# A change to a kernel

A Trainium2 kernel in raw Bass. Each change is traced through the code before it is run; then its result is given, and at the end why.

## The inputs

From the reference program:

~~~python
D_MODEL = 1024
BATCH = 1
SEQ = 512
DEPTH = 4
CHUNK = 64
N_META = 16
N_MIXERS = 3
N_POOL_LAYERS = (DEPTH + 2) // 3
N_DIFF_LAYERS = (DEPTH + 1) // 3
N_CONV_LAYERS = DEPTH // 3
POOL_WINDOWS = (2, 4, 8, 16)
POOL_GROUP = D_MODEL // len(POOL_WINDOWS)
DA_HEADS = 8
DA_HEAD_DIM = D_MODEL // (2 * DA_HEADS)
Q_BLOCK = 128
REL_BUCKETS = 32
REL_MAX_DIST = 128
CONV_WIDTH = 31
FFN_HIDDEN = ((8 * D_MODEL + 3 * 256 - 1) // (3 * 256)) * 256
RMS_EPS = 1e-6
LN_EPS = 1e-5
SUBLN_EPS = 1e-5
kernel_name = 'hybrid_pool_diffattn_conformer_trunk'
_drawn_inputs = setup_inputs
def setup_inputs(seed: int = 0) -> dict:
    key = jax.random.key(seed)
    ks = jax.random.split(key, 32)
    D, F = D_MODEL, FFN_HIDDEN
    return {
        'x': _normal(ks[0], (BATCH, SEQ, D), 1.0),
        'meta_tokens': _normal(ks[1], (N_META, D), 1.0),
        'norm_mix_g': 1.0 + _normal(ks[2], (DEPTH, D), 0.05),
        'norm_ffn_g': 1.0 + _normal(ks[3], (DEPTH, D), 0.05),
        'final_norm_g': 1.0 + _normal(ks[4], (D,), 0.05),
        'rel_bias_table': _normal(ks[5], (REL_BUCKETS, DA_HEADS), 0.5),
        'pool_w': _normal(ks[6], (N_POOL_LAYERS, len(POOL_WINDOWS), POOL_GROUP, POOL_GROUP), POOL_GROUP ** -0.5),
        'pool_b': _normal(ks[7], (N_POOL_LAYERS, D), 0.02),
        'pool_scale': 0.5 + _normal(ks[8], (N_POOL_LAYERS, D), 0.05),
        'attn_w_qkv': _normal(ks[9], (N_DIFF_LAYERS, D, 3 * D), D ** -0.5),
        'attn_w_o': _normal(ks[10], (N_DIFF_LAYERS, D, D), D ** -0.5),
        'attn_lambda_q1': _normal(ks[11], (N_DIFF_LAYERS, DA_HEAD_DIM), 0.1),
        'attn_lambda_k1': _normal(ks[12], (N_DIFF_LAYERS, DA_HEAD_DIM), 0.1),
        'attn_lambda_q2': _normal(ks[13], (N_DIFF_LAYERS, DA_HEAD_DIM), 0.1),
        'attn_lambda_k2': _normal(ks[14], (N_DIFF_LAYERS, DA_HEAD_DIM), 0.1),
        'attn_subln_g': 1.0 + _normal(ks[15], (N_DIFF_LAYERS, 2 * DA_HEAD_DIM), 0.05),
        'conv_w_in': _normal(ks[16], (N_CONV_LAYERS, D, 2 * D), D ** -0.5),
        'conv_b_in': _normal(ks[17], (N_CONV_LAYERS, 2 * D), 0.02),
        'conv_dw_w': _normal(ks[18], (N_CONV_LAYERS, CONV_WIDTH, D), CONV_WIDTH ** -0.5),
        'conv_dw_b': _normal(ks[19], (N_CONV_LAYERS, D), 0.02),
        'conv_ln_g': 1.0 + _normal(ks[20], (N_CONV_LAYERS, D), 0.05),
        'conv_ln_b': _normal(ks[21], (N_CONV_LAYERS, D), 0.02),
        'conv_w_out': _normal(ks[22], (N_CONV_LAYERS, D, D), D ** -0.5),
        'conv_b_out': _normal(ks[23], (N_CONV_LAYERS, D), 0.02),
        'ffn_w_gate': _normal(ks[24], (DEPTH, D, F), D ** -0.5),
        'ffn_w_up': _normal(ks[25], (DEPTH, D, F), D ** -0.5),
        'ffn_w_down': _normal(ks[26], (DEPTH, F, D), F ** -0.5),
    }
def setup_inputs(seed=0):
    import zlib
    import numpy as np
    out = dict(_drawn_inputs(seed))
    spreads = {}
    factors = {'conv_b_in': 6.062, 'conv_dw_b': 3.624, 'conv_ln_b': 6.416, 'conv_b_out': 4.35}
    for name, (base, spread) in spreads.items():
        noise = np.random.default_rng([zlib.crc32(name.encode()), seed]).standard_normal(out[name].shape)
        drawn = base * np.exp(spread * noise) if base else spread * noise
        out[name] = __import__('jax').numpy.asarray(drawn.astype(out[name].dtype))
    for name, factor in factors.items():
        out[name] = (out[name] * factor).astype(out[name].dtype)
    return out
~~~

## The kernel

This version passes the check below. Parts that the changes do not touch are left out, as marked.

~~~python
import math
from contextlib import ExitStack
import numpy as np
import concourse.bass as bass
from concourse import mybir
F32 = mybir.dt.float32
F32R = mybir.dt.float32r
I32 = mybir.dt.int32
ALU = mybir.AluOpType
ACT = mybir.ActivationFunctionType
ds = bass.ds
P = 128
D = 1024
SEQ = 512
META = 16
TOK = META + SEQ
HALF = TOK // 2
# ... lines 18 to 20 left out
HEADS = 8
HEAD_DIM = 64
# ... lines 23 to 35 left out
TILE_ROWS = (P, P, P, TOK - LAST - OVER - P, LAST)
# ... lines 37 to 42 left out
QT = SEQ // P
# ... lines 44 to 60 left out
LATE_HEADS = 2
# ... lines 62 to 109 left out
            phase(f"down{layer}", [LAST_F * P] * NB)
    first["down3"] = len(cols)
    cols.extend([SLOT] * LAST_F)
    return cols, first
def pairs_done(first, t):
    return FFN_PAIRS * sum(t >= first[f"down{layer}"] for layer in range(4))
class Placer:
    def __init__(self, nc, offset, end):
        self.nc, self.offset, self.end = nc, offset, end
    def __call__(self, name, shape, dt=F32):
        tensor = self.nc.alloc_sbuf_tensor_at(name, shape, dt, offset=self.offset)
        self.offset += -(-4 * int(np.prod(shape[1:])) // 32) * 32
        assert self.offset <= self.end, (name, self.offset - self.end)
        return tensor
class Memory:
    def __init__(self, nc, ctx):
        words = nc.sbuf_bytes_remaining // 4 - 16
        base = -(-nc.sbuf_base // 32) * 32
        end = nc.sbuf_base + 4 * words
        ctx.enter_context(nc.sbuf_tensor("arena", [P, words], F32))
        new = Placer(nc, base, end)
        self.h = new("h", [P, NB * TOK])
        self.y_hi = new("y_hi", [P, NB * TOK], F32R)
        self.y_lo = new("y_lo", [P, NB * TOK], F32R)
        self.w_raw = new("w_raw", [P, SLOTS, SLOT])
# ... lines 135 to 144 stand in the diff
        self.tok_t = new("tok_t", [P, 8])
        self.row_parts = new("row_parts", [P, 2 * QT])
        self.lam_s = new("lam_s", [P, 8])
        self.neg_lam = self.lam_s[:, 4:5]
        self.sub_gain = self.lam_s[:, 5:6]
        self.pool_bs = new("pool_bs", [P, 2, NB])
        keep = new.offset
        new = Placer(nc, keep, end)
        self.z_hi = new("z_hi", [P, TILES, D], F32R)
        z_lo_at = new.offset
        self.z_lo = new("z_lo", [P, TILES, D], F32R)
        self.bands = new("bands", [P, 4, BANDS], F32R)
        self.x_square = new("x_square", [P, NB * TOK])
        self.lam_rows = new("lam_rows", [P, 4, HEAD_DIM])
        self.lam_prod = new("lam_prod", [P, HEAD_DIM])
        self.table = new("table", [HEADS, BUCKETS])
        self.rel = new("rel", [HEADS, REL_PITCH])
        self.vec_rows = new("vec_rows", [ROWS, D])
        self.x_rows = new("x_rows", [P, TILES, D])
        new = Placer(nc, z_lo_at, z_lo_at + 4 * TILES * D)
        self.bands_raw = new("bands_raw", [P, 4, LOW0])
        new = Placer(nc, keep, z_lo_at)
        self.row_squares = new("row_squares", [P, TILES, D])
        new = Placer(nc, keep, end)
        self.hid_hi = new("hid_hi", [P, NB * TOK], F32R)
        self.hid_lo = new("hid_lo", [P, NB * TOK], F32R)
        t_at = new.offset
        self.t_hi = new("t_hi", [P, PRODUCTS, 4, HALF], F32R)
        t_lo_at = new.offset
        self.t_lo = new("t_lo", [P, PRODUCTS, 4, HALF], F32R)
        mix_at = new.offset
# ... lines 176 to 179 left out
        new = Placer(nc, keep + 4 * 4 * TOK, keep + 4 * 8 * TOK)
        self.x_low = new("x_low", [P, 4 * TOK])
        new = Placer(nc, keep + 4 * 12 * TOK, keep + 4 * 16 * TOK)
        self.x_high = new("x_high", [P, 4 * TOK])
        new = Placer(nc, mix_at, end)
        self.gate4 = new("gate4", [P, 4, HALF])
        self.up4 = new("up4", [P, 4, HALF])
        new = Placer(nc, keep, end)
# ... lines 188 to 190 left out
        self.k = new("k", [P, TOK])
        self.v = new("v", [P, TOK])
        self.q_hi = new("q_hi", [P, TOK], F32R)
        self.q_lo = new("q_lo", [P, TOK], F32R)
        self.k_hi = new("k_hi", [P, TOK], F32R)
        self.k_lo = new("k_lo", [P, TOK], F32R)
        self.v_hi = new("v_hi", [P, 5, P], F32R)
        self.v_lo = new("v_lo", [P, 5, P], F32R)
        self.wt_hi = new("wt_hi", [P, QT - 1, QT * P], F32R)
        self.wt_lo = new("wt_lo", [P, QT - 1, QT * P], F32R)
        self.wtm_hi = new("wtm_hi", [META, 5, P], F32R)
        self.wtm_lo = new("wtm_lo", [META, 5, P], F32R)
        self.scores = new("scores", [P, 2, TOK])
        self.weights0 = new("weights0", [P, TOK])
        self.weights1 = new("weights1", [P, TOK])
        self.weights_meta = new("weights_meta", [P, P])
        self.o_raw = new("o_raw", [P, TOK])
        self.o_sq = self.sumsq
        self.o_diag = self.square
        row_maxima = new("row_maxima", [P, 8])
        self.row_max, self.row_max1, self.neg_max = (row_maxima[:, 2 * n:2 * n + 2] for n in range(3))
        row_sums = new("row_sums", [P, 16])
        self.row_sum, self.row_eps = row_sums[:, 0:10], row_sums[:, 10:15]
        self.row_ratio = row_maxima[:, 6:7]
        self.o_x = new("o_x", [P, 5])
# ... lines 216 to 223 stand in the diff
        self.cv_sig = new("cv_sig", [P, TOK])
        self.cv_u = new("cv_u", [P, UPAD + TOK])
        self.cv_odd = new("cv_odd", [P, TOK])
        self.cv = new("cv", [P, NB * TOK])
        self.cv_sum = new("cv_sum", [P, TOK])
        self.cv_mean = new("cv_mean", [P, TOK])
        self.cv_square = new("cv_square", [P, NB * TOK])
        self.u_hi = new("u_hi", [P, 2, UPAD + TOK], F32R)
        self.u_lo = new("u_lo", [P, 2, UPAD + TOK], F32R)
        self.vec_hi = new("vec_hi", [P, NB * ROWS], F32R)
        self.vec_lo = new("vec_lo", [P, NB * ROWS], F32R)
        conv_at = new.offset
        self.cv_hi = new("cv_hi", [P, NB * TOK], F32R)
        self.cv_lo = new("cv_lo", [P, NB * TOK], F32R)
        new = Placer(nc, conv_at, new.offset)
        self.tap_hi = new("tap_hi", [P, 2, TENSOR_TAPS, P], F32R)
        self.tap_lo = new("tap_lo", [P, 2, TENSOR_TAPS, P], F32R)
        new = Placer(nc, t_at, t_lo_at)
        self.out_rows = new("out_rows", [P, QT, D])
        self.gain_rows = new("gain_rows", [P, D])
        self.out_squares = new("out_squares", [P, D])
class Semaphores:
    def __init__(self, sem):
        self.vec_in = sem("vec_in")
        self.lam_in = sem("lam_in")
# ... lines 249 to 300 left out
        self.turned = sem("turned")
# ... lines 302 to 307 left out
        self.o_diagonal = sem("o_diagonal")
# ... lines 309 to 350 left out
def wait(eng, sem, value):
    if not (isinstance(value, int) and value <= 0):
# ... lines 353 to 359 left out
def turn_number(h, what):
    if isinstance(h, int) and h == 1:
        return {"v": 0, "w01": 1, "w2": 2}[what]
    if isinstance(h, int) and h == HEADS + 1:
        return 6 * h - 9 + {"w3": 0, "sums": 1, "o": 2}[what]
    return h * 6 + ({"w3": 0, "v": 1, "sums": 2, "w01": 3, "o": 4, "w2": 5}[what] - 9)
def split_number(h, what):
    if isinstance(h, int) and h == 1:
# ... lines 368 to 374 left out
def trunk(nc, a, out):
# ... lines 376 to 378 left out
    with ctx:
# ... lines 380 to 383 left out
        ps = ctx.enter_context(nc.psum_tensor("ps", [P, 8, 512], F32))
# ... lines 385 to 418 left out
        def _(sp):
# ... lines 420 to 435 left out
            def load(off, i, per, src, at_col, width):
                slot = off % SLOTS
                sp.dma_start(m.w_raw[:, slot, at_col:at_col + width].rearrange("p (k c) -> p k c", k=src.shape[1]),
# ... lines 439 to 463 left out
            def load_ffn(layer):
                wg, wu, wd = (a[name][layer] for name in ("ffn_w_gate", "ffn_w_up", "ffn_w_down"))
                part0, down0 = first[f"part{layer}"], first[f"down{layer}"]
                def load_product_pair(i, q):
                    f0 = HEAD_F + 2 * q
                    for slot, (w, f) in enumerate(((wg, f0 + 1), (wg, f0), (wu, f0 + 1), (wu, f0))):
# ... lines 470 to 474 left out
                def load_part(i, j):
                    for c in range(4):
# ... lines 477 to 480 left out
                        rows = wd[0:4 * P, :] if j == 0 else wd[ds(i * (4 * P) + 4 * j * P, 4 * P), :]
                        load(c, 0, 4, rows[:, c * 2 * P:(c + 1) * 2 * P].rearrange("(k p) c -> p k c", p=P), 0, SLOT)
# ... lines 483 to 501 left out
            for n, name in enumerate(("attn_lambda_q1", "attn_lambda_k1", "attn_lambda_q2", "attn_lambda_k2")):
                sp.dma_start(m.lam_rows[:, n, :], a[name].to_broadcast([P, HEAD_DIM])).then_inc(s.lam_in, 16)
# ... lines 504 to 507 left out
            w = a["attn_w_qkv"][0]
            with sp.Fori(0, HEADS) as i:
                for c, (k0, n, c0) in enumerate(((0, 8, 0), (0, 8, D), (0, 4, 2 * D), (4, 4, 2 * D))):
                    free(t0 + c, i, 4)
                    load(t0 + c, i, 4, columns(w, k0 * P, n * P, i * P + c0), 0, n * P)
            load_out("attn_out", a["attn_w_o"][0], (8,), 4)
            load_ffn(1)
            w = a["conv_w_in"][0]
            load_pairs("conv_in", w[:, 0:D], w[:, D:2 * D], NB)
            load_out("conv_out", a["conv_w_out"][0], (8,), 4)
            load_ffn(2)
            load_pool("pool3", 1)
            load_ffn(3)
            sp.wait_ge(s.products, 2 * PRODUCTS * pair_of(3, FFN_PAIRS))
            sp.dma_start(m.gain_rows[:, :], a["final_norm_g"].rearrange("(o n) -> o n", o=1).to_broadcast([P, D]))\
                .then_inc(s.gain_in, 16)
            for i in range(QT):
                for ready, c in ((s.first_ready, 0), (s.second_ready, SEQ)):
                    sp.wait_ge(ready, i + 1)
                    sp.dma_start(out[0, i * P:(i + 1) * P, c:c + SEQ], m.out_rows[:, i, c:c + SEQ]).then_inc(s.out_done, 16)
            sp.wait_ge(s.out_done, 16 * 2 * QT)
        @block.gpsimd
        def _(pool):
            pool.memset(m.vec_rows[:, :], 0.0).then_inc(s.vec_zeroed, 1)
            pool.memset(m.tok_x[:, :], 1.0).then_inc(s.tok_cleared, 1)
# ... lines 533 to 538 stand in the diff
            pool.drain()
            for g, win in enumerate(WINDOWS):
                for at in (BAND0, FIRST0):
                    pool.memset(m.bands_raw[:, g, at:at + BAND_N], 1.0 / win)
            pool.drain()
            for g, win in enumerate(WINDOWS):
                for t in range(win - 1):
                    pool.memset(m.bands_raw[:, g, FIRST0 + t:FIRST0 + t + 1], 1.0 / (t + 1))
            pool.drain()
            for at in (BAND0, FIRST0):
                t = m.bands_raw[:, :, at:at + BAND_N]
                pool.affine_select(out=t, in_=t, compare_op=ALU.is_ge, fill=0.0, base=0, pattern=[[0, 4], [1, BAND_N]],
                                   channel_multiplier=-1)
            pool.drain()
            for at in (BAND0, FIRST0):
                for g, win in enumerate(WINDOWS):
                    t = m.bands_raw[:, g, at:at + BAND_N]
                    pool.affine_select(out=t, in_=t, compare_op=ALU.is_ge, fill=0.0, base=win - 1, pattern=[[-1, BAND_N]],
                                       channel_multiplier=1)
            pool.drain()
            diagonal = m.ident[:, :].rearrange("p (o c) -> p o c", o=1).to_broadcast([P, 4, P])
            for at in (BAND0, FIRST0):
                t = m.bands_raw[:, :, at:at + P]
                e = pool.tensor_tensor(t, t, diagonal, ALU.subtract)
            e.then_inc(s.band_built, 1)
# ... lines 564 to 567 left out
                    pool.wait_ge(s.h_ready, NB * hn + 1)
                pool.memset(m.sumsq[:, :], 0.0)
                pool.drain()
                with pool.Fori(0, NB) as d:
                    if r in SUMS_OF_SQUARES:
                        pool.wait_ge(s.square_ready, d + (squares_before(r) + 1))
                        square = blk(m.cv_square if r == R_FFN2 else m.x_square, d)
                    else:
                        pool.wait_ge(s.h_ready, d + (NB * hn + 1))
                        pool.tensor_tensor(m.square[:, :], blk(m.h, d), blk(m.h, d), ALU.mult)
                        pool.drain()
                        square = m.square[:, :]
                    pool.tensor_tensor(m.sumsq[:, :], m.sumsq[:, :], square, ALU.add).then_inc(s.sumsq_ready, 1)
                    pool.drain()
            pool.wait_ge(s.table_in, 16)
            pool.memset(m.rel[:, REL_N:], 0.0)
            for i0, n, b in bucket_runs():
                last = pool.tensor_copy(m.rel[:, i0:i0 + n], m.table[:, b:b + 1].to_broadcast([HEADS, n]))
            pool.drain().then_inc(s.rel_ready, 1)
            sum_squares(R_FFN0, H_POOL0)
            sum_squares(R_ATTN, H_FFN0)
            pool.wait_ge(s.tile_used, first["attn"])
            pool.wait_ge(s.rel_out, 16)
            pool.dma_start(m.bias[:, :].rearrange("p (h n) -> p h n", h=HEADS),
                           bass.AP(rel_dram.tensor, -REL0 - BIAS0, [[REL_PITCH - 1, P], [P * REL_PITCH, HEADS], [1, TOK]]))\
                .then_inc(s.bias_in, 16)
            pool.memset(m.weights_meta[:, :], 0.0)
            pool.memset(m.row_sum[:, :], 1.0)
            pool.wait_ge(s.bias_in, 16)
            for hd in range(HEADS):
                pool.memset(m.bias[0:CHUNK, hd * TOK + BIAS0 + CHUNK:(hd + 1) * TOK], MASKED)
            pool.drain()
            pool.tensor_copy(m.bias_cur[:, :], m.bias[:, 0:TOK]).then_inc(s.bias_cur_ready, 1)
            def row_factors(hd):
                x, r, t, v = m.o_x[:, :], m.o_r[:, :], m.o_t[:, :], m.o_v[:, :]
                pool.wait_ge(s.o_guessed, hd + 1)
                for step in range(2):
                    pool.tensor_tensor(t, r, r, ALU.mult)
                    pool.drain()
                    pool.tensor_tensor(t, t, x, ALU.mult)
                    pool.drain()
                    if step == 0:
                        pool.tensor_scalar(v, t, 0.375, -1.25, ALU.mult, ALU.add)
                        pool.drain()
                        pool.tensor_tensor(t, v, t, ALU.mult)
                        pool.drain()
                        pool.tensor_scalar(t, t, 1.0, 1.875, ALU.mult, ALU.add)
                    else:
                        pool.tensor_scalar(t, t, -0.5, 1.5, ALU.mult, ALU.add)
# ... lines 617 to 626 stand in the diff
                row_factors(hd - 1)
            for hd in range(HEADS - LATE_HEADS + 1, HEADS):
                pool.wait_ge(s.scores_read, hd * 5)
                pool.tensor_copy(m.bias_cur[:, :], m.bias[:, hd * TOK:(hd + 1) * TOK]).then_inc(s.bias_cur_ready, 1)
            sum_squares(R_FFN1, H_ATTN)
            sum_squares(R_CONV, H_FFN1)
            pool.memset(m.cv_sum[:, :], 0.0)
            pool.drain()
            with pool.Fori(0, NB - 1) as d:
                pool.wait_ge(s.cv_ready, d + 1)
                pool.tensor_tensor(m.cv_sum[:, :], m.cv_sum[:, :], blk(m.cv, d), ALU.add).then_inc(s.cv_summed, 1)
                pool.drain()
            sum_squares(R_FFN2, H_CONV)
            pool.wait_ge(s.bands_out, 16)
            pool.wait_ge(s.tile_used, first["down2"] + 1)
            pool.dma_start(m.bands[:, :, :], bands_dram).then_inc(s.bands_in, 16)
            sum_squares(R_POOL3, H_FFN2)
            pool.wait_ge(s.tok_ready, 2)
            for d in range(NB):
                pool.wait_ge(s.y_ready, NB * Y_POOL3 + d + 1)
                pool.tensor_tensor(blk(m.h, d), blk(m.h, d), m.pool_bs[:, 1, d:d + 1].to_broadcast([P, TOK]), ALU.add)\
                    .then_inc(s.h_biased, 1)
            sum_squares(R_FFN3, H_POOL3)
        @block.tensor
        def _(pe):
            def chunk(bank, half, slot, col, x_hi, x_lo, begin, end):
                for w, xs in ((m.w_hi, (x_hi, x_lo)), (m.w_lo, (x_hi,))):
                    for n, x in enumerate(xs):
                        for hf in range(1 if half == SEQ else 2):
                            mm = pe.matmul(ps[:, bank + hf, 0:half], w[:, slot, col:col + P], x(hf),
# ... lines 657 to 660 left out
            def sum_tokens(r, starts=(0, 128, 256, 384, TOK - P), bank=7):
                pe.wait_ge(s.sumsq_ready, NB * (pool_sums(r) + 1))
                for n, t in enumerate(starts):
                    if t + P > TOK:
                        pe.matmul(ps[:, bank, n:n + 1], m.sumsq[:, TOK - P:TOK], m.ones[:, 0:1], start=True, stop=True)
                    rows = min(P, TOK - t)
                    mm = pe.matmul(ps[0:rows, bank, n:n + 1], m.sumsq[:, t:t + rows], m.ones[:, 0:1], start=True,
                                   stop=True)
                mm.then_inc(s.token_sums, 1)
            def sum_squares(r, square, between=None):
                nth = SUMS_OF_PAIRS.index(r)
                for j in range(PAIRS):
# ... lines 673 to 675 left out
                    for n, t in enumerate((0, 128, 256, 384, TOK - P)):
                        mm = pe.matmul(ps[:, 7, n * PAIRS + j:n * PAIRS + j + 1], blk(square, 2 * j, t, P),
                                       m.ones[:, 0:1], start=True, stop=True)
                mm.then_inc(s.token_sums, 1)
            def spread_rstd(r):
                pe.wait_ge(s.diag_ready, spreads(r) + 1)
                for hf in range(2):
                    mm = pe.matmul(ps[:, 6 + hf, 0:HALF], m.ones[:, :], m.square[:, hf * HALF:(hf + 1) * HALF],
                                   start=True, stop=True)
                mm.then_inc(s.rstd_sums, 1)
            def pool_layer(name, which, r, yn, hn):
                t0 = first[name]
                def rows_times_weights(i):
                    base = 2 * (i % 4)
                    rows = TILE_ROWS[i]
# ... lines 691 to 694 left out
                    for g in range(4):
# ... lines 696 to 698 left out
                        out = ps[0:rows, base + g // 2, (g % 2) * 256:(g % 2 + 1) * 256]
                        for k in range(2):
                            at = (2 * g + k) * TOK + TILE_STARTS[i]
                            for n, (y, w) in enumerate(((m.y_hi, m.w_hi), (m.y_lo, m.w_hi), (m.y_hi, m.w_lo))):
                                mm = pe.matmul(out, y[:, at:at + rows], w[:, (t0 + g) % SLOTS, k * 256:(k + 1) * 256],
# ... lines 704 to 720 left out
            def windows(d, which, hn):
# ... lines 722 to 733 left out
                for i, out, c0, c1 in ((1, low, P, CUT), (2, high, 0, WIDE), (3, high, OVER + P - CUT - 1, CUT), (4, high, WIDE - LAST, WIDE)):
                    hi, lo = z_of(i)
                    at = BAND0 + c0 + (CUT if i > 1 else 0) - TILE_STARTS[i]
                    for n, z in enumerate((hi, lo)):
# ... lines 738 to 740 left out
            def convolve(c, par):
                pe.wait_ge(s.taps_ready, c + 1)
                pe.wait_ge(s.u_lo_ready, c + 1)
                for tap in range(TENSOR_TAPS):
                    for n, (w, u) in enumerate(((m.tap_hi, m.u_hi), (m.tap_hi, m.u_lo), (m.tap_lo, m.u_hi))):
# ... lines 746 to 810 left out
            def out_layer(name, hn, x_hi, x_lo, split, per_round, ready, ready0, entry, t0=0, half=HALF):
                tile0 = first[name]
                per = per_round * len(split)
                def round_of(i, head):
                    for g in range(per_round):
# ... lines 816 to 821 left out
                        for c, n in enumerate(split):
# ... lines 823 to 854 left out
            def ffn(layer, r, yn, hn, t0=0, half=HALF, pooled=None):
# ... lines 856 to 861 left out
                def products(i, q, kind):
# ... lines 863 to 866 left out
                    def product(sub, t, bank):
                        for k in range(4):
                            at = sub * SUB + k * P
                            for n, (w, b) in enumerate(((hi, m.t_hi), (hi, m.t_lo), (lo, m.t_hi))):
                                mm = pe.matmul(ps[:, bank, 0:hw], w[:, at:at + P], b[:, t, k, 0:hw],
# ... lines 872 to 950 left out
                def down_rows():
# ... lines 952 to 954 left out
                    def rows_of(i, b, k0, k1):
                        at, c = META + i * P, b * SEQ
                        bank = ps[:, 2 * i + b, :]
                        if k0 == 0:
                            for d in range(4):
                                col = (4 * b + d) * TOK + at
                                pe.matmul(bank[:, d * P:(d + 1) * P], m.h[:, col:col + P], m.ident[:, :], start=d == 0,
                                          stop=False, is_transpose=True)
                        for k in range(k0, k1):
# ... lines 964 to 966 left out
                            for n, (x, w) in enumerate(((x_hi, w_hi), (x_lo, w_hi), (x_hi, w_lo))):
                                mm = pe.matmul(bank, x, w, start=False, stop=k == LAST_F - 1 and n == 2)
# ... lines 969 to 999 left out
            def project(h, par, c, k0, k1):
                head = isinstance(h, int) and h == 0
# ... lines 1002 to 1020 left out
            def score(h, par, j):
                wait(pe, s.scores_read, h * 5 + j)
                q0 = META + j * P if j < QT else 0
                for part, k0, k1 in score_parts(j):
                    col = part * HALF
                    for n, (q, k) in enumerate(((m.q_hi, m.k_hi), (m.q_lo, m.k_hi), (m.q_hi, m.k_lo))):
                        for c in range(2):
                            rows = slice(c * HEAD_DIM, (c + 1) * HEAD_DIM)
                            mm = pe.matmul(ps[:, (4, proj_banks(par, 1))[part] + c, col:col + k1 - k0], q[rows, q0:q0 + P],
                                           k[rows, k0:k1], start=n == 0, stop=n == 2)
                mm.then_inc(s.scores_done, 1)
            def turn_weights(h, tiles_j):
                for n, j in enumerate(tiles_j):
                    w = (m.weights0, m.weights1)[j % 2]
                    pe.wait_ge(s.weights_ready, h * 5 + (j + 1))
                    for i in range(j + 1):
                        col = (i * len(tiles_j) + n) * P
                        pe.transpose(ps[:, 7, col:col + P], w[:, META + i * P:META + (i + 1) * P], m.ident[:, :])
                    mm = pe.transpose(ps[:, 6, n * P:(n + 1) * P], w[:, 0:P], m.ident[:, :])
                return mm
            def weights_times_v(h):
                parts = [(0, META, m.wtm_hi[:, 0:QT, :].rearrange("p j e -> p (j e)"),
                          m.wtm_lo[:, 0:QT, :].rearrange("p j e -> p (j e)"), 0)]
                for i in range(QT):
                    row, cols_i = (i, slice(i * P, QT * P)) if i < QT - 1 else (1, slice(0, P))
                    parts.append((i + 1, P, m.wt_hi[:, row, cols_i], m.wt_lo[:, row, cols_i], i * P))
                for n, (vi, rows, hi, lo, q0) in enumerate(parts):
                    for x, (v, w) in enumerate(((m.v_hi, hi), (m.v_hi, lo), (m.v_lo, hi))):
                        pe.matmul(ps[:, 4, q0:QT * P], v[0:rows, vi, :], w, start=n == 0 and x == 0,
                                  stop=n == QT and x == 2)
                for x, (v, w) in enumerate(((m.v_hi, m.wtm_hi), (m.v_hi, m.wtm_lo), (m.v_lo, m.wtm_hi))):
                    mm = pe.matmul(ps[:, 5, 0:META], v[0:META, 0, :], w[:, QT, 0:META], start=x == 0, stop=x == 2)
                mm.then_inc(s.pv_done, 1)
            def o_sums(h):
                pe.wait_ge(s.o_squares, h + 1)
                for n in range(QT + 1):
                    q0 = META + n * P if n < QT else 0
                    mm = pe.matmul(ps[:, 6, n:n + 1], m.o_sq[:, q0:q0 + P], m.ones[:, 0:1], start=True, stop=True)
# ... lines 1059 to 1064 stand in the diff
            def turn_rows(rows, meta):
                for i, tile in enumerate(rows):
                    pe.transpose(ps[:, 7, i * P:(i + 1) * P], tile, m.ident[:, :])
                pe.transpose(ps[:, 6, 0:P], meta, m.ident[:, :]).then_inc(s.turned, 1)
            def banks67_free(h, what):
                wait(pe, s.turned_lo, turn_number(h, what))
            def attn_out(g, k):
                tile = first["attn_out"] + g
                if k == 0:
                    pe.wait_ge(s.lo_ready, tile + 1)
                    if g == 0:
                        pe.wait_ge(s.qkv_read, 3 * HEADS)
                    elif g == 1:
                        pe.wait_ge(s.scores_read, 5 * HEADS - 1)
                    elif g == 2:
                        pe.wait_ge(s.o_copied, HEADS)
                    elif g == 3:
                        pe.wait_ge(s.o_normed, HEADS)
                    elif g >= 4:
                        pe.wait_ge(s.h_ready, NB * H_ATTN + g - 3)
                pe.wait_ge(s.o_lo_ready, k + 1)
                mm = chunk(2 * (g % 4), HALF, tile % SLOTS, k * P, operand(m.o_hi, k, 0, HALF),
                           operand(m.o_lo, k, 0, HALF), k == 0, k == HEADS - 1)
                if k == HEADS - 1:
                    mm.then_inc(s.tile_used, 1)
            def turn_last_weights(h):
# ... lines 1091 to 1093 left out
                pe.transpose(ps[:, 6, P:2 * P], m.weights_meta[:, :], m.ident[:, :]).then_inc(s.turned, 1)
            def attention_step(h, par, proj, mid, old):
                h1, h2 = h - 1, h - 2
                last = isinstance(h, int) and h == HEADS
# ... lines 1098 to 1110 left out
                if proj and isinstance(h, int) and h == 0:
# ... lines 1112 to 1135 left out
                if proj and isinstance(h, int) and h == 0:
                    spread_rstd(R_ATTN)
                if mid:
                    banks67_free(h, "w01")
                    turn_weights(h1, (0, 1)).then_inc(s.turned, 1)
# ... lines 1141 to 1152 left out
                if mid:
                    banks67_free(h, "w2")
                    turn_weights(h1, (2,)).then_inc(s.turned, 1)
# ... lines 1156 to 1177 left out
            for i, n in enumerate(TILE_ROWS):
# ... lines 1179 to 1181 left out
                for d in range(NB):
                    mm = pe.transpose(ps[:, 2 * (i % 3) + d // 4, (d % 4) * P:(d % 4) * P + n],
                                      m.x_rows[0:n, i, d * P:(d + 1) * P], m.ident[0:n, 0:n])
                mm.then_inc(s.rows_turned, 1)
            pe.wait_ge(s.vec_in, 16 * 12)
            for d in range(NB):
                mm = pe.transpose(ps[:, 7, d * ROWS:(d + 1) * ROWS], m.vec_rows[:, d * P:(d + 1) * P],
                                  m.ident[0:ROWS, 0:ROWS])
# ... lines 1190 to 1206 left out
            for hf in range(2):
                pe.matmul(ps[:, 4 + hf, 0:HALF], m.ones[:, :], m.cv_sum[:, hf * HALF:(hf + 1) * HALF],
# ... lines 1209 to 1211 left out
            for hf in range(2):
                mm = pe.matmul(ps[:, 4 + hf, 0:HALF], m.ones[:, :], blk(m.cv, NB - 1, hf * HALF, HALF),
# ... lines 1214 to 1233 left out
        def _(act):
# ... lines 1235 to 1305 left out
            def ffn(layer, hn, yn, row, t0=0, n=TOK):
# ... lines 1307 to 1347 left out
                def unit(i, q, kind, begin, between, second, third):
                    begin()
                    act.wait_ge(s.products, i * 28 + (PRODUCTS * matrix_of(layer, q, kind) + 1))
                    bank, dst = (0, m.sumsq[:, 0:hw]) if kind == "gate" else (1, m.sumsq[:, HALF:HALF + hw])
                    act.activation(dst, ps[:, bank, 0:hw], ACT.Copy).then_inc(s.snaps, 1)
# ... lines 1353 to 1409 left out
            def exponentials(h, j):
                rows = P if j < QT else META
                keys = META + (j + 1) * P if j < QT else META
                act.wait_ge(s.scores_read, h * 5 + (j + 1))
                for c in range(2):
                    e = act.activation(m.scores[0:rows, c, 0:keys], m.scores[0:rows, c, 0:keys], ACT.Exp,
                                       bias=m.neg_max[0:rows, c:c + 1], accum_out=m.row_sum[0:rows, 5 * c + j:5 * c + j + 1])
                e.then_inc(s.exps_ready, 1)
            def weights_hi(h, what, j0, j1):
                act.wait_ge(s.turned, turn_number(h, what) + 1)
# ... lines 1420 to 1439 left out
            def attention_step(h, proj, mid, old):
                h1, h2 = h - 1, h - 2
                t0 = first["attn"]
                if not (isinstance(h, int) and h <= 2):
# ... lines 1444 to 1454 left out
                if mid:
                    act.wait_ge(s.turned, turn_number(h, "v") + 1)
# ... lines 1457 to 1474 left out
                if proj:
                    wait(act, s.scores_done, h * 5)
                    for c, (hi, x) in enumerate(((m.q_hi, m.q), (m.k_hi, m.k))):
# ... lines 1478 to 1485 left out
            for i, n in enumerate(TILE_ROWS):
# ... lines 1487 to 1497 left out
            act.dma_start(rel_dram, rel_once.rearrange("h (o n) -> h o n", o=1).to_broadcast([HEADS, P, REL_PITCH]))\
# ... lines 1499 to 1509 left out
            def conv_gate(c):
# ... lines 1511 to 1513 left out
                for tap in range(TENSOR_TAPS):
                    for dst, w in ((m.tap_hi, m.vec_hi), (m.tap_lo, m.vec_lo)):
                        e = act.activation(dst[:, par, tap, :], m.ident[:, :], ACT.Copy,
# ... lines 1517 to 1554 left out
        def _(dve):
            def split_lo(t, i, per, n):
# ... lines 1557 to 1560 left out
                dve.tensor_tensor(m.w_lo[:, slot, 0:n], m.w_raw[:, slot, 0:n],
                                  m.w_hi[:, slot, 0:n].bitcast(F32), ALU.subtract).then_inc(s.lo_ready, 1)
            def y_lo(d, yn, row, t0, n):
                dve.wait_ge(s.y_hi_ready, d + (NB * yn + 1))
                dve.scalar_tensor_tensor(out=blk(m.y_lo, d, t0, n), in0=blk(m.h, d, t0, n), scalar=vec_col(row, d),
                                         in1=blk(m.y_hi, d, t0, n).bitcast(F32), op0=ALU.mult, op1=ALU.subtract)\
# ... lines 1567 to 1589 left out
            def rstd_of(r, eps, n=5, spread=True):
# ... lines 1591 to 1604 left out
                for i in range(QT):
                    dve.tensor_scalar(m.square[:, i * P:(i + 1) * P], m.ident[:, :], m.tok_r[:, i:i + 1], None,
                                      ALU.mult)
                dve.tensor_scalar(m.square[:, QT * P:TOK], m.ident[:, P - META:P], m.tok_r[:, QT:QT + 1], None,
# ... lines 1609 to 1635 left out
            def pool_layer(name, which, r, yn, hn, row):
# ... lines 1637 to 1646 left out
                if name == "pool0":
# ... lines 1648 to 1650 left out
                    dve.tensor_tensor(m.bands[:, :, LOW0:BANDS], m.bands_raw[:, :, FIRST0:FIRST0 + EDGE],
                                      m.bands[:, :, FIRST0:FIRST0 + EDGE].bitcast(F32), ALU.subtract)\
# ... lines 1653 to 1663 left out
                for i in range(TILES):
# ... lines 1665 to 1667 left out
                    dve.scalar_tensor_tensor(out=two[0], in0=ps[0:n, base:base + 2, :], scalar=m.tok_r[0:n, i:i + 1],
                                             in1=two[1].bitcast(F32), op0=ALU.mult, op1=ALU.subtract)\
# ... lines 1670 to 1695 left out
            def ffn(layer, r, yn, row, t0=0, half=HALF):
# ... lines 1697 to 1707 left out
                def factor_lo(nth, first_t, n_t, src):
                    dve.wait_ge(s.t_hi_ready, 4 * layer + nth)
                    at = (slice(None), slice(first_t, first_t + n_t) if n_t > 1 else first_t, slice(None), slice(0, hw))
                    dve.tensor_tensor(m.t_lo[at], src, m.t_hi[at].bitcast(F32), ALU.subtract).then_inc(s.t_ready, 1)
                def factors_first():
                    low, high = x_blocks(True, hw), x_blocks(False, hw)
                    dve.wait_ge(s.x_made, 2 * layer + 1)
                    dve.tensor_tensor(low[:, 1], low[:, 1], low[:, 0], ALU.subtract)
                    factor_lo(1, B11, 1, low[:, 0])
                    factor_lo(2, B21, 2, high)
                def factors_second():
                    low, high = x_blocks(True, hw), x_blocks(False, hw)
                    dve.drain()
                    dve.tensor_tensor(high[:, 1], high[:, 1], low[:, 1], ALU.subtract)
                    dve.drain()
                    dve.tensor_tensor(high[:, 0], high[:, 0], high[:, 1], ALU.subtract)
                    dve.tensor_tensor(low[:, 0], high[:, 1], low[:, 0], ALU.subtract).then_inc(s.x_made, 1)
                def pair(f):
# ... lines 1726 to 1741 left out
                    dve.tensor_tensor(blk(m.hid_lo, f, t0, n), m.hid[:, 0:n], blk(m.hid_hi, f, t0, n).bitcast(F32),
                                      ALU.subtract).then_inc(s.hidden_ready, 1)
# ... lines 1744 to 1747 left out
                def operands_lo(i, q, kind, step):
# ... lines 1749 to 1751 left out
                    at = slice(sub * SUB, (sub + c1 - c0) * SUB)
                    dve.wait_ge(s.op_hi, i * 12 + (3 * mat + step))
                    dve.tensor_tensor(lo[:, at], raw_of(kind, c0, c1), hi[:, at].bitcast(F32), ALU.subtract)\
                       .then_inc(s.op_lo, 1)
                def other_sums(i, q, kind):
                    dve.drain()
                    dve.tensor_tensor(raw_of(kind, 2, 3), raw_of(kind, 0, 1), raw_of(kind, 2, 3), ALU.subtract)
                    dve.drain()
                    two = raw_of(kind, 0, 4).rearrange("p (b c) -> p b c", b=2)[:, :, SUB:2 * SUB]
                    s2 = raw_of(kind, 2, 3).rearrange("p (o c) -> p o c", o=1).to_broadcast([P, 2, SUB])
                    dve.tensor_tensor(two, two, s2, ALU.subtract).then_inc(s.sums_ready, 1)
# ... lines 1763 to 1767 left out
                def add_c11(i, q, kind):
# ... lines 1769 to 1772 left out
                    s1 = m.sumsq[:, at:at + hw].rearrange("p (o n) -> p o n", o=1).to_broadcast([P, 2, hw])
                    dve.tensor_tensor(dst[:, 0:2, 0:hw], ps[:, 2:4, 0:hw], s1, ALU.add).then_inc(s.c11_ready, 1)
                def add_c22(i, q, kind):
# ... lines 1776 to 1779 left out
                    g = dst[:, 1:2, 0:hw].to_broadcast([P, 2, hw])
# ... lines 1781 to 1793 left out
                def mixed_lo(i, q, b):
                    dve.wait_ge(s.mixed_hi, i * 2 + (pair_of(layer, q) + 1))
                    dve.tensor_tensor(hid_pair(m.hid_lo, b, t0, hw), four(m.up4, hw),
                                      hid_pair(m.hid_hi, b, t0, hw).bitcast(F32), ALU.subtract).then_inc(s.mixed, 1)
# ... lines 1798 to 1816 left out
                def tile_lo(i, j, c):
                    dve.wait_ge(s.hi_ready, i * 4 + (part0 + 4 * j + c + 1))
                    dve.tensor_tensor(m.w_lo[:, c, :], m.w_raw[:, c, :], m.w_hi[:, c, :].bitcast(F32), ALU.subtract)\
# ... lines 1820 to 1863 left out
                if layer == 3:
                    for c in range(SLOTS, LAST_F):
                        at = slice((c - SLOTS) * SLOT, (c - SLOTS + 1) * SLOT)
                        dve.wait_ge(s.hi_ready, down0 + c + 1)
                        dve.tensor_tensor(m.y_lo[:, at], m.w_raw[:, (down0 + c) % SLOTS, :], m.y_hi[:, at].bitcast(F32),
                                          ALU.subtract).then_inc(s.lo_ready, 1)
                    return
                out_rounds(f"down{layer}", 1, 2, half, t0, None, yn, row, (0, 2, 4, 6))
            def row_maxima(h, par, j):
                rows = P if j < QT else META
# ... lines 1874 to 1880 left out
                for part, k0, k1 in score_parts(j):
                    top = (m.row_max, m.row_max1)[part]
                    for c in range(2):
                        bank = (4, proj_banks(par, 1))[part] + c
                        dve.tensor_tensor_reduce(out=m.scores[0:rows, c, k0:k1],
                                                 in0=ps[0:rows, bank, part * HALF:part * HALF + k1 - k0],
                                                 in1=m.bias_cur[0:rows, col + k0:col + k1], scale=1.0,
                                                 scalar=m.row_max[0:rows, c:c + 1] if part else LOWEST,
                                                 op0=ALU.add, op1=ALU.max, accum_out=top[0:rows, c:c + 1])
                    dve.drain()
                dve.tensor_scalar(m.neg_max[0:rows, :], top[0:rows, :], -1.0, None, ALU.mult)\
                   .then_inc(s.scores_read, 1)
            def combine(h, j):
                rows = P if j < QT else META
# ... lines 1895 to 1897 left out
                dve.reciprocal(m.row_ratio[0:rows, :], m.row_sum[0:rows, 5 + j:6 + j])
                dve.drain()
                dve.tensor_scalar(m.row_ratio[0:rows, :], m.row_ratio[0:rows, :], m.row_sum[0:rows, j:j + 1],
                                  m.neg_lam[0:rows, 0:1], ALU.mult, ALU.mult)
                dve.drain()
                dve.scalar_tensor_tensor(out=w[0:rows, 0:keys], in0=m.scores[0:rows, 1, 0:keys],
                                         scalar=m.row_ratio[0:rows, 0:1], in1=m.scores[0:rows, 0, 0:keys],
# ... lines 1905 to 1909 left out
            def weights_lo(h, what, j0, j1):
# ... lines 1911 to 1913 left out
                at = (slice(None), slice(0, keys), slice(j0 * P, (j1 + 1) * P))
                dve.tensor_tensor(m.wt_lo[at], ps[:, 7, 0:keys * n * P].rearrange("p (i e) -> p i e", e=n * P),
                                  m.wt_hi[at].bitcast(F32), ALU.subtract)
                if j1 == QT - 1:
                    dve.tensor_tensor(m.wt_lo[:, 1, 0:P], ps[:, 7, keys * P:QT * P], m.wt_hi[:, 1, 0:P].bitcast(F32),
                                      ALU.subtract)
                dve.tensor_tensor(m.wtm_lo[:, j0:last, :],
                                  ps[0:META, 6, 0:(last - j0) * P].rearrange("p (j e) -> p j e", e=P),
                                  m.wtm_hi[:, j0:last, :].bitcast(F32), ALU.subtract).then_inc(s.turned_lo, 1)
            def guess_factors(h, step):
                dve.wait_ge(s.turned, turn_number(step, "sums") + 1)
                dve.scalar_tensor_tensor(out=m.o_x[:, :], in0=ps[:, 6, 0:QT + 1], scalar=1.0 / P,
                                         in1=m.row_eps[:, :], op0=ALU.mult, op1=ALU.add).then_inc(s.turned_lo, 1)
                if isinstance(h, int) and h >= HEADS - LATE_HEADS:
                    dve.wait_ge(s.o_diagonal, h)
                rsqrt_seed(m.o_x[:, :], m.o_r[:, :]).then_inc(s.o_guessed, 1)
                if not (isinstance(h, int) and h >= HEADS - LATE_HEADS):
                    return
                rsqrt_steps(m.o_x[:, :], m.o_r[:, :], m.o_t[:, :])
                for j in range(QT):
                    dve.tensor_scalar(m.o_diag[:, j * P:(j + 1) * P], m.ident[:, :], m.o_r[:, j:j + 1], None, ALU.mult)
                dve.tensor_scalar(m.o_diag[0:META, QT * P:TOK], m.ident[0:META, 0:META], m.o_r[0:META, QT:QT + 1],
                                  None, ALU.mult).then_inc(s.o_diagonal, 1)
            def norm_rows(h, step):
                dve.wait_ge(s.turned, turn_number(step, "o") + 1)
# ... lines 1939 to 1944 left out
            def o_lo(h):
                dve.wait_ge(s.o_hi_ready, h + 1)
                dve.tensor_tensor(blk(m.o_lo, h), m.o_raw[:, :], blk(m.o_hi, h).bitcast(F32), ALU.subtract)\
# ... lines 1948 to 1953 left out
            def attention_step(h, par, proj, mid, old):
                h1, h2 = h - 1, h - 2
                t0 = first["attn"]
                if not (isinstance(h, int) and h <= 2):
# ... lines 1958 to 1968 left out
                if proj:
                    if isinstance(h, int) and h == 0:
# ... lines 1971 to 1973 left out
                if mid:
                    dve.wait_ge(s.turned_hi, split_number(h, "v") + 1)
                    dve.tensor_tensor(m.v_lo[:, 1:, :], ps[:, 7, :].rearrange("p (j e) -> p j e", j=QT),
                                      m.v_hi[:, 1:, :].bitcast(F32), ALU.subtract)
                    dve.tensor_tensor(m.v_lo[0:META, 0, :], ps[0:META, 6, 0:P], m.v_hi[0:META, 0, :].bitcast(F32),
                                      ALU.subtract).then_inc(s.turned_lo, 1)
# ... lines 1980 to 2001 left out
                if proj:
                    read_projection(h, par, 2, m.v, 1.0)
                    for c, (lo, hi, x) in enumerate(((m.q_lo, m.q_hi, m.q), (m.k_lo, m.k_hi, m.k))):
                        dve.wait_ge(s.qk_hi_ready, h * 2 + (c + 1))
                        dve.tensor_tensor(lo[:, :], x[:, :], hi[:, :].bitcast(F32), ALU.subtract)\
# ... lines 2007 to 2015 left out
            for i, n in enumerate(TILE_ROWS):
# ... lines 2017 to 2035 left out
            dve.scalar_tensor_tensor(out=m.neg_lam[:, :], in0=m.lam_s[:, 3:4], scalar=-LAM_INIT,
                                     in1=m.lam_s[:, 2:3], op0=ALU.add, op1=ALU.subtract)
# ... lines 2038 to 2051 left out
            dve.tensor_tensor(m.vec_lo[:, :], m.vec[:, :], m.vec_hi[:, :].bitcast(F32), ALU.subtract)\
# ... lines 2053 to 2057 left out
            def conv_block(c):
# ... lines 2059 to 2072 left out
                for n, tap in enumerate(range(TENSOR_TAPS, TAPS)):
# ... lines 2074 to 2083 left out
                    if n == 3:
                        dve.wait_ge(s.u_hi_ready, c + 1)
                        dve.tensor_tensor(m.u_lo[:, par, :], m.cv_u[:, :], m.u_hi[:, par, :].bitcast(F32),
                                          ALU.subtract).then_inc(s.u_lo_ready, 1)
                    if n == 9 and not (isinstance(c, int) and c == 0):
# ... lines 2089 to 2100 left out
            for c in range(NB):
                dve.tensor_tensor(blk(m.cv, c), blk(m.cv, c), m.cv_mean[:, :], ALU.subtract)\
# ... lines 2103 to 2109 left out
            def cv_lo(c):
                dve.wait_ge(s.cv_hi_ready, c + 1)
                dve.tensor_tensor(blk(m.cv_lo, c), blk(m.cv, c), blk(m.cv_hi, c).bitcast(F32), ALU.subtract)\
# ... lines 2113 to 2154 left out
~~~

## The check

Each version is built for the chip and then run in the instruction-level simulator with its race detector on. The run must end, and the outputs must be finite and agree with the reference within bounds. A version can fail by a data race, a semaphore race, a deadlock, NaN or inf, wrong values, a read of memory that it has not written, or a refusal by the build. The simulator fills memory that was never written with NaN and refuses most reads of bytes that still belong to an earlier tile.

## Change 1, to the kernel above

~~~diff
--- before.py
+++ after.py
@@ -135,10 +135,13 @@
         self.w_hi = new("w_hi", [P, SLOTS, SLOT], F32R)
         self.w_lo = new("w_lo", [P, SLOTS, SLOT], F32R)
         self.ident = new("ident", [P, P])
+        ones_at = new.offset
         self.ones = new("ones", [P, P])
+        self.ones_r = Placer(nc, ones_at, new.offset)("ones_r", [P, P], F32R)
         self.vec = new("vec", [P, NB * ROWS])
         self.rstd = new("rstd", [P, TOK])
         self.sumsq = new("sumsq", [P, TOK])
+        square_at = new.offset
         self.square = new("square", [P, TOK])
         self.tok_x = new("tok_x", [P, 8])
         self.tok_r = new("tok_r", [P, 8])
@@ -216,8 +219,12 @@
         self.o_r = new("o_r", [P, 5])
         self.o_t = new("o_t", [P, 5])
         self.o_v = new("o_v", [P, 5])
+        self.o_f_hi = new("o_f_hi", [P, 5], F32R)
+        self.o_f_lo = new("o_f_lo", [P, 5], F32R)
         self.o_hi = new("o_hi", [P, NB * TOK], F32R)
         self.o_lo = new("o_lo", [P, NB * TOK], F32R)
+        diag_hi = Placer(nc, square_at, square_at + 4 * TOK)("o_diag_hi", [P, TOK], F32R)
+        self.o_diagonals = (diag_hi[:, :], new("o_diag_lo", [P, TOK], F32R)[:, :])
         new = Placer(nc, keep, end)
         self.cv_a = new("cv_a", [P, TOK])
         self.cv_gate = new("cv_gate", [P, TOK])
@@ -533,6 +540,7 @@
             pool.memset(m.ident[:, :], 0.0)
             pool.memset(m.ones[:, :], 1.0)
             pool.drain()
+            pool.tensor_copy(m.ones_r[:, :], m.ones[:, :])
             pool.affine_select(out=m.ident[:, :], in_=m.ident[:, :], compare_op=ALU.not_equal, fill=1.0, base=0,
                                pattern=[[-1, P]], channel_multiplier=1).then_inc(s.consts_ready, 1)
             pool.memset(m.bands_raw[:, :, :], 0.0)
@@ -617,10 +625,20 @@
                     pool.drain()
                     pool.tensor_tensor(r, t, r, ALU.mult)
                     pool.drain()
-                for j in range(QT):
-                    pool.tensor_scalar(m.o_diag[:, j * P:(j + 1) * P], m.ident[:, :], m.o_r[:, j:j + 1], None, ALU.mult)
-                pool.tensor_scalar(m.o_diag[0:META, QT * P:TOK], m.ident[0:META, 0:META], m.o_r[0:META, QT:QT + 1],
-                                   None, ALU.mult).then_inc(s.o_diagonal, 1)
+                pool.tensor_copy(m.o_f_hi[:, :], r)
+                pool.drain()
+                pool.tensor_tensor(m.o_f_lo[:, :], r, m.o_f_hi[:, :].bitcast(F32), ALU.subtract)
+                ident4 = m.ident[:, :].rearrange("p (o c) -> p o c", o=1).to_broadcast([P, QT, P])
+                for n, f in enumerate((m.o_f_hi, m.o_f_lo)):
+                    if n == 1:
+                        pool.drain()
+                    d = m.o_diagonals[n]
+                    pool.tensor_tensor(d[:, 0:QT * P].rearrange("p (j c) -> p j c", j=QT), ident4,
+                                       f[:, 0:QT].bitcast(F32).rearrange("p (j o) -> p j o", o=1).to_broadcast([P, QT, P]),
+                                       ALU.mult)
+                    e = pool.tensor_tensor(d[0:META, QT * P:TOK], m.ident[0:META, 0:META],
+                                           f[0:META, QT:QT + 1].bitcast(F32).to_broadcast([META, META]), ALU.mult)
+                e.then_inc(s.o_diagonal, 1)
             with pool.Fori(1, HEADS - LATE_HEADS + 1) as hd:
                 pool.wait_ge(s.scores_read, hd * 5)
                 pool.tensor_copy(m.bias_cur[:, :], m.bias[:, ds(hd * TOK, TOK)]).then_inc(s.bias_cur_ready, 1)
@@ -1059,6 +1077,13 @@
                 mm.then_inc(s.turned, 1)
             def spread_factors(h):
                 pe.wait_ge(s.o_diagonal, h + 1)
+                if not (isinstance(h, int) and h >= HEADS - LATE_HEADS):
+                    for cols_n, bank, width, rows in ((slice(0, QT * P), 7, QT * P, P), (slice(QT * P, TOK), 6, META, META)):
+                        for n, d in enumerate(m.o_diagonals):
+                            mm = pe.matmul(ps[:, bank, 0:width], m.ones_r[0:rows, :], d[0:rows, cols_n], start=n == 0,
+                                           stop=n == 1)
+                    mm.then_inc(s.turned, 1)
+                    return
                 pe.matmul(ps[:, 7, 0:QT * P], m.ones[:, :], m.o_diag[:, 0:QT * P], start=True, stop=True)
                 pe.matmul(ps[:, 6, 0:META], m.ones[0:META, :], m.o_diag[0:META, QT * P:TOK], start=True, stop=True)\
                     .then_inc(s.turned, 1)
~~~

### Trace

1. The diff, hunk by hunk.
 - `Memory`, fixed part: `ones_r` (F32R, [128,128]) over the bytes of `ones`; `square_at` records where `square` starts.
 - `Memory`, attention part: `o_f_hi` and `o_f_lo` ([128,5]); `o_diag_hi` over `square`; `o_diag_lo` ([128,528]), new, after `o_lo`.
 - Pool start: `pool.tensor_copy(m.ones_r, m.ones)` between the drain and the `affine_select` that signals `consts_ready`.
 - `row_factors`: five `tensor_scalar` become a copy, a subtraction and four products; `o_diagonal` still rises once.
 - `spread_factors`: for heads below 6, four F32R matmuls into banks 7 and 6 and one `turned` increment.

2. `ones_r`. The bytes are written by `pool.memset(m.ones[:, :], 1.0)`, then comes `pool.drain()`, then the copy reads and rewrites them under F32R. Each element maps onto itself, and 1.0 survives any rounding. The type view is produced by an instruction with an F32R output before any matmul names it.

3. Can PE meet the copy unfinished? The copy has no increment; the following `affine_select` carries `consts_ready`. The Trainium skill (GPSIMD Engine Reference) says that core k starts N+1 when it finishes its share of N, and that completion needs all eight cores. So the select completes only after each core has gone past its share of the copy. It also calls the Pool queue strict FIFO. The select touches `ident` only, written before the drain. This closes.

4. Space in the attention part. Added bytes: 20 rounds to 32, twice, plus 2112, so 2176 in all. The printed sizes can be summed:
 - Fixed: `h`, `y_hi`, `y_lo` 3*16896 = 50688; weights, if `SLOTS` is 4 and `SLOT` is 1024, 3*16384 = 49152; `ident` and `ones` 1024; `rstd`, `sumsq`, `square` 6336; small ones about 224; `vec` 32*`ROWS`.
 - Attention: `bias` 16896, `bias_cur` 2112, q/k/v 6336, their splits 8448, v splits 5120, `wt` 12288, `wtm` 5120, `scores` 4224, two weights 4224, meta 512, `o_raw` 2112, small ones about 224, `o_hi` and `o_lo` 33792, making 101408; with the additions 103584.
 - With about 50 vector rows (49 model rows counted from the inputs plus the sub-norm gain) `vec` is 1600, and the total is 212608. The usable size by the SBUF page is 208 KiB = 212992, less 64 here. That leaves roughly 300 bytes at most. `ROWS` and `SLOTS` are in left-out lines and the value of `sbuf_base` is not printed, so the sum cannot be finished exactly; on these numbers it fits, narrowly.

5. `diag_hi` uses `Placer(nc, square_at, square_at + 4 * TOK)`: 2112 bytes, and 2112 is 66*32, so the assertion holds with equality. `ones_r` is 512 bytes inside 512.

6. `row_factors`, Pool neighbours. After the last Newton step `r` is drained. The copy writes `o_f_hi`; drain; the subtraction reads `r` and `o_f_hi`. Then n = 0 reads `o_f_hi`, already drained, and n = 1 first runs `pool.drain()`, which covers `o_f_lo`. The next head writes `o_f_hi` again only after many drains. No stale read appears.

7. Shapes. `ident4` is [128,4,128] with a broadcast middle dimension; `f[:, 0:QT]` becomes [128,4,1] broadcast to [128,4,128]; the output is `d[:, 0:512]` viewed as [128,4,128]. Element (p,j,c) is ident[p,c]*f[p,j], as the former loop gave. The meta product is [16,16] with column 4. All operands are SBUF, legal for Pool, and partitions come from dim 0.

8. Uninitialised bytes? `diag` rows 16 to 127 of columns 512 to 527 are not written by the new code. The matmul takes `d[0:rows, cols_n]` with rows = 16 there, so only written bytes are read. The column-4 factors outside the meta rows are copied, but the former steps already computed over all of `r`.

9. Does overwriting race with PE? For head 0 to 5, Pool waits `o_guessed >= hd + 1`. `guess_factors` waits `turned` for that head's sums, which PE issues after the previous head's `spread_factors`. The Trainium skill (TensorE page) says matmuls complete in program order, so the earlier reads of both diagonals have ended. The second buffer gets the same order as the first. Pool's read of `o_r` still precedes `o_diagonal`, which PE needs before it goes on.

10. Changeover at head 6. Pool serves `Fori(1, 7)`, so `hd - 1` is 0 to 5. DVE takes 6 and 7 where `h` is a Python integer, at steps 8 and 9. PE uses the same test; step 8 is compared as an integer (`h == HEADS`). DVE waits `o_diagonal >= 6` before head 6, hence after Pool's products; the sums wait also puts PE's read of head 5's `diag_hi` behind. `square` is then plain F32 read with `m.ones`. The types match on each side.

11. PE group. Bank 7, width 512: start at n = 0, stop at n = 1, one whole bank. Bank 6, width 16, likewise. K is equal within each product: 128 by 128, and 16 by 16. Only the final matmul carries `then_inc(s.turned, 1)`, one per head as before, so `turn_number` holds. The readers of banks 6 and 7 and their guards are unchanged.

12. Values. `hi + lo` reproduces r to nearly fp32, and multiplying by 1 or 0 keeps it. The sum over partitions picks one nonzero term. The precision is close to the former fp32 product.

13. Moved buffers: `o_hi` and `o_lo` shift by 64 bytes. The later FFN buffers overlay them as before; `o_diag_lo` is last read for head 5.

14. Weighing. No race or count fault was found. The riskiest new access is the write of `o_diag_lo`: its order is closed by `pool.wait_ge(s.o_guessed, hd + 1)`, its place by the assertion in `Placer`, with a narrow margin that rests on unseen constants. The forecast is a pass, with a build refusal for space as the main alternative.

Verdict before the run: it passes the check (chance of passing: 80 in 100).

### Result

The version read memory that it had not written, or went out of bounds.

~~~text
RuntimeError: Attempt to read data for sbuf tensor ones_56 (id: 14) accessed memory that's potentially conflicting with
  - ones_r_57 (line 120, 
~~~

## Trying a fix

The message, cut after "(line 120, ", says that a read through `ones_56` met bytes in conflict with `ones_r_57`. Step 2 argued that the values survive and that an instruction with an F32R output produces `ones_r` before any matmul names it. The change places two tensors on the same 512 bytes per partition. Pool writes `ones` by memset and then `ones_r` by `tensor_copy`, so the newer writer is `ones_r`. Every later F32 matmul, such as `sum_tokens` or `spread_rstd`, still names `m.ones`, which nothing writes again. The added `Placer` line and the copy set this off. This repair gives both types one tensor, since a separate one would cost 512 bytes in a space that looks nearly full. `ones` becomes an F32 view of `ones_r`. `ident` serves as the F32 source of the copy, which leaves an F32R result as the only writer. `o_diag_hi` over `square` differs: each printed use writes its bytes anew before reading.

~~~diff
--- before.py
+++ after.py
@@ -136,7 +136,6 @@
         self.w_lo = new("w_lo", [P, SLOTS, SLOT], F32R)
         self.ident = new("ident", [P, P])
-        ones_at = new.offset
-        self.ones = new("ones", [P, P])
-        self.ones_r = Placer(nc, ones_at, new.offset)("ones_r", [P, P], F32R)
+        self.ones_r = new("ones_r", [P, P], F32R)
+        self.ones = self.ones_r[:, :].bitcast(F32)
         self.vec = new("vec", [P, NB * ROWS])
         self.rstd = new("rstd", [P, TOK])
@@ -538,8 +537,10 @@
             pool.memset(m.vec_rows[:, :], 0.0).then_inc(s.vec_zeroed, 1)
             pool.memset(m.tok_x[:, :], 1.0).then_inc(s.tok_cleared, 1)
+            pool.memset(m.ident[:, :], 1.0)
+            pool.drain()
+            pool.tensor_copy(m.ones_r[:, :], m.ident[:, :])
+            pool.drain()
             pool.memset(m.ident[:, :], 0.0)
-            pool.memset(m.ones[:, :], 1.0)
             pool.drain()
-            pool.tensor_copy(m.ones_r[:, :], m.ones[:, :])
             pool.affine_select(out=m.ident[:, :], in_=m.ident[:, :], compare_op=ALU.not_equal, fill=1.0, base=0,
                                pattern=[[-1, P]], channel_multiplier=1).then_inc(s.consts_ready, 1)
~~~

Both types now name one tensor, so no second owner of the bytes is left. The drains order the ones in `ident`, the copy, the zeros and the select, and `consts_ready` comes after all of them. No space or count changes. The remaining risks are a left-out use of `m.ones` that needs a tensor rather than a view, and a fault in the later diagonals, above all the overlay of `o_diag_hi` on `square`, which this early stop hid. Chance of passing: 77 in 100.

The patched version passed the check.

The run confirms that one tensor with two views clears the refusal; the patched version was not run on a chip. It only quiets the check: the same bytes still hold 1.0 for the same reads. The shared bytes stay, and Pool gains two drains, neither tested alone. "Every later F32 matmul" is false: the one in `down_rows` names `m.ident`. No other printed place needs mending.

## Why change 1 failed

The rule that decides the case comes from the check: most reads of bytes last written through one tensor are refused when they go through another tensor placed over them. Before the change `ones` was the only printed tensor through which its bytes were written (`arena` spans them too, but no printed line writes through it). Pool wrote them ahead of `consts_ready`, so each read under that name was accepted.

On a chip, not run, the bytes would hold 1.0 under either name, and the copy is in place, element by element. `consts_ready` rises on a later Pool instruction that all cores must complete. So only the checker objects.

The trace in hindsight. Step 2 went wrong. It said "Each element maps onto itself, and 1.0 survives any rounding" and closed on the value. It assumed that a tensor's name does not matter while the bytes are right. It asked who writes `ones_r` before its first read, and never asked who writes `ones` after that copy and before its next read. The printed `sum_squares`, `o_sums` and the late-head branch of `spread_factors` are further readers of `m.ones`, beside those that the try names.

Step 10 is right about the types but leaves the same question unasked, namely which tensor last wrote the bytes of `m.ones`: "`square` is then plain F32 read with `m.ones`. The types match on each side." Step 14 left the pair out of its risks. Step 9's order for the diagonals holds, and the patched version passes with `o_diag_hi` still over `square`. The space sum in step 4 recounts to 212608, and the run got as far as the simulator, so space did not stop it.

To carry over. When a change places a second tensor over the bytes of another, list every read under the old name that follows a write under the new one, and find a write under the old name between the two. Equal bytes do not satisfy this checker.
